# A change to a kernel

A Trainium2 kernel in raw Bass. Each change is traced through the code before it is run; then its result is given, and at the end why.

## The inputs

From the reference program:

~~~python
D_MODEL = 1024
BATCH = 1
SEQ = 256
DEPTH = 2
CHUNK = 64
N_MIXERS = 2
POOL_WINDOWS = (2, 4, 8, 16)
N_POOL_GROUPS = len(POOL_WINDOWS)
POOL_GROUP_DIM = D_MODEL // N_POOL_GROUPS
HEAD_DIM = 64
N_HEADS = D_MODEL // HEAD_DIM
Q_BLOCK = 128
D_FF_DENSE = ((8 * D_MODEL // 3 + 127) // 128) * 128
N_EXPERTS = 8
TOP_K = 2
D_FF_EXPERT = 7 * D_MODEL // 2
RMS_EPS = 1e-6
N_POOL_LAYERS = (DEPTH + 1) // 2
N_ATTN_LAYERS = DEPTH // 2
N_DENSE_LAYERS = (DEPTH + 1) // 2
N_MOE_LAYERS = DEPTH // 2
NEG_INF = -1e30
kernel_name = "hybrid_pool_fox_moe_trunk"
_drawn_inputs = setup_inputs
def setup_inputs(seed: int = 0) -> dict:
    key = jax.random.key(seed)
    ks = jax.random.split(key, 16)
    D, H = D_MODEL, N_HEADS
    def nrm(k, shape, fan_in):
        return jax.random.normal(k, shape, jnp.float32) * (fan_in ** -0.5)
    x = jax.random.normal(ks[0], (BATCH, SEQ, D), jnp.float32)
    norm_g = 1.0 + 0.05 * jax.random.normal(ks[1], (DEPTH, 4, D), jnp.float32)
    pool_w = nrm(ks[2], (N_POOL_LAYERS, N_POOL_GROUPS, POOL_GROUP_DIM, POOL_GROUP_DIM), POOL_GROUP_DIM)
    pool_scale = 1.0 + 0.1 * jax.random.normal(ks[3], (N_POOL_LAYERS, D), jnp.float32)
    attn_w_in = nrm(ks[4], (N_ATTN_LAYERS, D, 3 * D + H), D)
    attn_b_f = 3.0 + 0.5 * jax.random.normal(ks[5], (N_ATTN_LAYERS, H), jnp.float32)
    attn_w_out = nrm(ks[6], (N_ATTN_LAYERS, D, D), D)
    ffn_w_gate = nrm(ks[7], (N_DENSE_LAYERS, D, D_FF_DENSE), D)
    ffn_w_up = nrm(ks[8], (N_DENSE_LAYERS, D, D_FF_DENSE), D)
    ffn_w_down = nrm(ks[9], (N_DENSE_LAYERS, D_FF_DENSE, D), D_FF_DENSE)
    moe_w_router = nrm(ks[10], (N_MOE_LAYERS, D, N_EXPERTS), D)
    moe_w_gate = nrm(ks[11], (N_MOE_LAYERS, N_EXPERTS, D, D_FF_EXPERT), D)
    moe_w_up = nrm(ks[12], (N_MOE_LAYERS, N_EXPERTS, D, D_FF_EXPERT), D)
    moe_w_down = nrm(ks[13], (N_MOE_LAYERS, N_EXPERTS, D_FF_EXPERT, D), D_FF_EXPERT)
    return {"x": x, "norm_g": norm_g, "pool_w": pool_w, "pool_scale": pool_scale,
            "attn_w_in": attn_w_in, "attn_b_f": attn_b_f, "attn_w_out": attn_w_out,
            "ffn_w_gate": ffn_w_gate, "ffn_w_up": ffn_w_up, "ffn_w_down": ffn_w_down,
            "moe_w_router": moe_w_router, "moe_w_gate": moe_w_gate,
            "moe_w_up": moe_w_up, "moe_w_down": moe_w_down}
def setup_inputs(seed=0):
    import zlib
    import numpy as np
    out = dict(_drawn_inputs(seed))
    spreads = {}
    factors = {}
    for name, (base, spread) in spreads.items():
        noise = np.random.default_rng([zlib.crc32(name.encode()), seed]).standard_normal(out[name].shape)
        drawn = base * np.exp(spread * noise) if base else spread * noise
        out[name] = __import__('jax').numpy.asarray(drawn.astype(out[name].dtype))
    for name, factor in factors.items():
        out[name] = (out[name] * factor).astype(out[name].dtype)
    return out
~~~

## The kernel

This version passes the check below. Parts that the changes do not touch are left out, as marked.

~~~python
from contextlib import ExitStack, nullcontext
import numpy as np
import concourse.bass as bass
from concourse import mybir
P = 128
D = 1024
KB = D // P
T = 256
TB = T // P
HALF = 512
POOL_WINDOWS = (2, 4, 8, 16)
POOL_G = len(POOL_WINDOWS)
# ... lines 13 to 20 left out
E = 8
F_EXP = 3584
N_EG = F_EXP // HALF
# ... lines 24 to 34 left out
ROUND_UNITS = 6 * N_EG
PAIRS = E // 2
X_PAIRS = 4
# ... lines 38 to 45 left out
LAST_YG = 10
# ... lines 47 to 60 left out
    for tb in range(TB):
# ... lines 62 to 65 left out
    for tb in range(TB):
# ... lines 67 to 74 left out
    for tb in range(TB):
# ... lines 76 to 83 left out
def is_pair(p, n):
    return isinstance(p, int) and p == n
# ... lines 86 to 89 left out
def trunk(nc, x_d, norm_g, pool_w, pool_scale, w_in, b_f, w_out, ffn_gate, ffn_up, ffn_down,
# ... lines 91 to 98 left out
    with ExitStack() as ctx:
        def sb(name, shape, dt=f32):
            return ctx.enter_context(nc.sbuf_tensor(name, shape, dt))
        def sem(name):
            return ctx.enter_context(nc.semaphore(name))
        with nc.sbuf_tensor("order", [P, 8], f32) as order, nc.sbuf_tensor("order_i", [P, 8], u32) as order_i:
# ... lines 105 to 108 left out
        root_t = sb("root_t", [P, 8, TB])
        rstd = sb("rstd", [P, 8, TB])
        gain_t6 = sb("gain_t6", [P, KB])
        bf = sb("bf", [H, 1])
        with nc.sbuf_tensor("raw_lo", [P, RAW_SLOTS, UNIT], f32r) as raw_lo:
# ... lines 114 to 117 left out
        xn = sb("xn", [P, TB, D])
        with nc.sbuf_tensor("x_t", [P, KB, T], f32) as x_t:
            pass
        with nc.sbuf_tensor("h_e", [P, 2, KB, P], f32r) as h_e:
            pass
        h_hi = sb("h_hi", [P, KB, T], f32r)
        with nc.sbuf_tensor("raw_h", [P, UNIT], f32) as raw_h:
            pass
        with nc.sbuf_tensor("raw_h_lo", [P, UNIT], f32r) as raw_h_lo:
            pass
        with nc.sbuf_tensor("pool_y", [P, TB, D], f32) as pool_y:
            pass
        h_lo = sb("h_lo", [P, KB, T], f32r)
        with nc.sbuf_tensor("o_hi", [P, KB, T], f32r) as o_hi:
            pass
        y = sb("y", [P, TB, D])
        with nc.sbuf_tensor("gain", [P, 2, D], f32) as gain:
# ... lines 135 to 141 left out
        with nc.sbuf_tensor("aT_b2", [P, HALF], f32) as aT_b2:
# ... lines 143 to 145 left out
        with nc.sbuf_tensor("small_w", [P, KB, H + E], f32) as small_w:
# ... lines 147 to 152 left out
        with nc.sbuf_tensor("bands", [P, POOL_G, 3 * P], f32) as bands, \
                nc.sbuf_tensor("scale", [P, D], f32) as scale:
            pass
        with ExitStack() as attn:
            def sa(name, shape, dt=f32):
                return attn.enter_context(nc.sbuf_tensor(name, shape, dt))
            with nc.sbuf_tensor("w_hi_q", [P, UNIT], f32r) as w_hi_q:
# ... lines 160 to 172 left out
            with nc.sbuf_tensor("w_hi_h", [P, UNIT], f32r) as w_hi_h:
                pass
            head_row = sa("head_row", [LO_ROW + H, H, P], f32r)
            with nc.sbuf_tensor("silu_w", [P, HALF], f32) as silu_w, nc.sbuf_tensor("act_w", [P, HALF], f32) as act_w, \
                    nc.sbuf_tensor("aT_hi_w", [P, HALF], f32r) as aT_hi_w, \
                    nc.sbuf_tensor("aT_lo_w", [P, HALF], f32r) as aT_lo_w:
                pass
            with nc.sbuf_tensor("h_whole", [P, KB, T], f32) as h_whole:
                pass
            o_lo = sa("o_lo", [P, KB, T], f32r)
            with nc.sbuf_tensor("norm_rows", [KB, P], f32) as norm_rows, nc.sbuf_tensor("ident8", [KB, KB], f32) as ident8:
                pass
            with nc.sbuf_tensor("w_hi_v", [P, UNIT], f32r) as w_hi_v:
# ... lines 186 to 189 left out
        ye = sb("ye", [P, D])
# ... lines 191 to 213 left out
        with nc.sbuf_tensor("raw_extra_lo", [P, EXTRA_SLOTS - 1, UNIT], f32r) as raw_extra_lo:
            pass
        raw_extra = sb("raw_extra", [P, EXTRA_SLOTS - 1, UNIT])
        bank = [ctx.enter_context(nc.psum_tensor(f"bank{i}", [P, HALF], f32)) for i in range(8)]
# ... lines 218 to 223 left out
        def last_out(tb, half):
            return bank[(3, 5, 6, 7)[2 * tb + half]][:, :]
# ... lines 226 to 229 left out
        b_used = sem("b_used")
# ... lines 231 to 253 left out
        sqrt_done = sem("sqrt_done")
        gain_in = [sem("gain_in0"), sem("gain_in1")]
        out_in = sem("out_in")
        sq_done = sem("sq_done")
# ... lines 258 to 264 left out
        yg_done = sem("yg_done")
        x_done = sem("x_done")
# ... lines 267 to 299 left out
        pairs_done = sem("pairs_done")
        gates_done = sem("gates_done")
        rank_copied = sem("rank_copied")
        sel_done = sem("sel_done")
        gT_psum = sem("gT_psum")
        gT_done = sem("gT_done")
# ... lines 306 to 312 stand in the diff
        last_psum = sem("last_psum")
        down_half = sem("down_half")
        sel_ready = sem("sel_ready")
        pool_step = sem("pool_step")
        landed, on_slot = [], [0] * RAW_SLOTS
        for u in range(MOE_U0):
# ... lines 319 to 329 left out
        def of_a(j):
            return j if j < ROUND_UNITS else j + ROUND_UNITS
# ... lines 332 to 384 left out
        def b_cols(s):
            return D if s < N_BG - 1 else HALF
        def j_gate_b(s):
            return ROUND_UNITS + (0, 8, 20, 32)[s]
        def j_up_b(s):
            return ROUND_UNITS + (4, 12, 24, 34)[s]
        def j_down_b(s):
            return ROUND_UNITS + (16, 28, 36, 40)[s]
        def used_b(p, j):
            return p * (2 * ROUND_UNITS) + 2 * (j - ROUND_UNITS + 1)
        def sq_at(n, tb):
            if n == 0:
                return tb + 1
            if n == 7:
                return 20 + 2 * tb + 2
            before, pre = 2 + 6 * ((n - 1) // 2), n % 2 == 0
            if n < 3 or n > 4:
                return before + (4 + tb + 1 if pre else 2 * tb + 2)
            return before + 3 * tb + (3 if pre else 2)
# ... lines 404 to 412 left out
            return t[:, 4 * (b % 2):4 * (b % 2) + 4, (b // 2) * P:(b // 2 + 1) * P]
        def h_at(phase, b):
            return tb_of(b) + 1 if phase == 1 else 2 + 4 * (phase - 2) + b + 1
        def tb_of(b):
            return b // 2
        def input_bank(phase, b):
# ... lines 419 to 424 stand in the diff
            def rows(w, first, blocks, col, n):
                return w[first * P:(first + blocks) * P, col:col + n].rearrange("(b p) n -> p b n", p=P)
            def row_pairs(w, first):
                return w[first * P:(first + 2) * P, :].rearrange("(p b) n -> p (b n)", b=2)[:, None, :]
            def load(u, src, n):
                if u >= RAW_SLOTS:
                    sp.wait_ge(unit_used, u - RAW_SLOTS + 1)
                sp.dma_start(part(raw, u % RAW_SLOTS, n), src).then_inc(raw_in[u % RAW_SLOTS], 16)
            for tb in range(TB):
                sp.dma_start(x[:, tb, :], x_d[0, tb * P:(tb + 1) * P, :]).then_inc(x_in[tb], 16)
            sp.dma_start(bands[:, :, :], bands_d).then_inc(bands_in, 16)
            load(0, pool_w[0].rearrange("g (b p) n -> p (g b) n", p=P), FG)
            sp.dma_start(scale[:, :], pool_scale.to_broadcast([P, D])).then_inc(scale_in, 16)
            sp.dma_start(gain[:, 1, :], norm_g[0, 1:2, :].to_broadcast([P, D])).then_inc(pool_gain_in, 16)
            sp.dma_start(consts[:, :], consts_d).then_inc(consts_in, 16)
            sp.dma_start(gain_t[:, :], norm_g[0, 2, :].rearrange("(k p) -> p k", p=P),
# ... lines 441 to 443 left out
            sp.dma_start(small_w[:, :, 0:H],
                         w_in[0, :, 3 * D:3 * D + H].rearrange("(k p) n -> p k n", p=P)).then_inc(small_in, 16)
            sp.dma_start(small_w[:, :, H:H + E],
                         w_router[0].rearrange("(k p) n -> p k n", p=P)).then_inc(small_in, 16)
            sp.dma_start(gain_t6[:, :], norm_g[1, 2, :].rearrange("(k p) -> p k", p=P),
                         allow_slow_non_contiguous=True).then_inc(small_in, 16)
            sp.dma_start(bf[:, :], b_f.rearrange("o h -> h o")).then_inc(small_in, 16)
            for s in range(1, N_FS):
# ... lines 452 to 455 left out
                for i in range(units_f(s - 1)):
                    load(u_down(s - 1) + i, rows(ffn_down[0], f_block(s - 1) + 2 * i, 2, 0, D), D)
            for i in range(2):
                load(u_down(LAST_FS) + i, rows(ffn_down[0], f_block(LAST_FS) + 2 * i, 2, 0, D), D)
            for i in range(4):
                load(V_U0 + i, rows(w_in[0], 4 * (i % 2), 4, 2 * D + (i // 2) * HALF, HALF), HALF)
            for j in range(H // 2):
                u = QK_U0 + j
                sp.wait_ge(unit_used, u - RAW_SLOTS + 1)
                for i in range(2):
                    sp.dma_start(part(raw, u % RAW_SLOTS, T)[:, :, i * P:(i + 1) * P],
                                 rows(w_in[0], 0, KB, i * D + j * P, P)).then_inc(raw_in[u % RAW_SLOTS], 16)
            for i in range(4):
                load(OUT_U0 + i, rows(w_out[0], 2 * i, 2, 0, D), D)
            def matrix(w, e):
                return w[0, bass.ds(e, 1), :, :].rearrange("a k n -> (a k) n")
            def raw_free(p, j):
                pair, at = divmod(j, PAIR_UNITS)
                if at < ROUND_UNITS:
                    sp.wait_ge(unit_used, p * ROUND_UNITS + (pair * ROUND_UNITS + MOE_U0 + at + 1))
                else:
                    sp.wait_ge(b_used, p * (2 * ROUND_UNITS) + (pair * 2 * ROUND_UNITS + used_b(0, at)))
            def load_e(p, j, src, n):
# ... lines 479 to 481 left out
                elif EXPERT_RING[j] < RAW_SLOTS:
                    sp.wait_ge(unit_used, MOE_U0 - RAW_SLOTS + EXPERT_RING[j] + 1)
                else:
                    sp.wait_ge(*[(unit_used, OUT_U0), (unit_used, OUT_U0 + 1), (unit_used, MOE_U0), (x_done, 6),
                                 (x_done, 6)][EXPERT_RING[j] - RAW_SLOTS])
                sp.dma_start(blocks_of(raw_slot(s), n), src).then_inc(raw_in[s], 16)
            def expert_a(p, e, ahead=0):
                at = ahead * 2 * ROUND_UNITS
                gate_e, up_e, down_e = matrix(moe_gate, e), matrix(moe_up, e), matrix(moe_down, e)
                for s in range(-1, N_BG):
                    if s < N_BG - 1:
                        n, blocks = b_cols(s + 1), KB // units_b(s + 1)
                        for u in range(units_b(s + 1)):
                            load_e(p, at + j_gate(s + 1) + u, rows(gate_e, blocks * u, blocks, (s + 1) * D, n), n)
# ... lines 496 to 498 left out
                    if s < N_BG - 1:
                        for u in range(units_b(s + 1)):
                            load_e(p, at + j_up(s + 1) + u, rows(up_e, blocks * u, blocks, (s + 1) * D, n), n)
# ... lines 502 to 504 left out
            def expert_b(p, e):
                gate_e, up_e, down_e = matrix(moe_gate, e), matrix(moe_up, e), matrix(moe_down, e)
                for s in range(-1, N_BG):
                    if s < N_BG - 1:
                        n, blocks = b_cols(s + 1), KB // units_b(s + 1)
                        for u in range(units_b(s + 1)):
                            load_e(p, j_gate_b(s + 1) + u, rows(gate_e, blocks * u, blocks, (s + 1) * D, n), n)
                        for u in range(units_b(s + 1)):
                            load_e(p, j_up_b(s + 1) + u, rows(up_e, blocks * u, blocks, (s + 1) * D, n), n)
# ... lines 514 to 516 left out
            def of_table(at):
                return sp.value_load(rtab_i[0:1, bass.ds(at, 1)], min_val=0, max_val=E - 1)
            expert_a(0, 0)
            sp.wait_ge(rtab_done, 1)
            pairs = sp.value_load(rtab_i[0:1, 0:1], min_val=PAIRS, max_val=PAIRS + X_PAIRS)
            with sp.Fori(0, pairs) as p:
# ... lines 523 to 534 stand in the diff
                sc.wait_ge(raw_in[source], arrived)
                if used is not None:
                    sc.wait_ge(unit_used, used)
                nc.scalar.activation(to, raw_slot(source), ACT.Copy).then_inc(hi_ready, 1)
            def hi(u):
                split_hi(hi_slot(u), slot_of(u), landed[u], hi_free(u))
            def squares(n, tb):
                if n:
                    sc.wait_ge(x_done, n - 2 + tb + 1)
                if n == 6 and tb == 1:
                    sc.wait_ge(x_front, 1)
                    sc.wait_ge(sq_done, sq_at(6, 0))
                nc.scalar.activation(ye[:, :] if n == 6 else xn[:, tb, :], x[:, tb, :], ACT.Square,
                                     accum_out=sums[:, n, tb, 0:1]).then_inc(sq_done, 1)
            def post_squares(n, tb, source, ready, squared, after=None):
                sc.wait_ge(*ready)
                for half in range(2):
                    if half == 1 and after is not None:
                        sc.wait_ge(yg_done, after)
                    nc.scalar.activation(squared(tb, half), source(tb, half), ACT.Square,
                                         accum_out=sums[:, n, tb, half:half + 1]).then_inc(sq_done, 1)
            def in_xn(tb, half):
                return xn[:, tb, half * HALF:(half + 1) * HALF]
# ... lines 558 to 561 left out
            def input_hi(phase, blocks=range(TB)):
                for b in [2 * tb + i for tb in blocks for i in range(2)]:
                    sc.wait_ge(tr_done, 4 * phase + b + 1)
                    nc.scalar.activation(input_part(h_hi, phase, b), bank_blocks(phase, b),
                                         ACT.Copy).then_inc(h_hi_done, 1)
            def gained(k, columns, tb):
                return nc.scalar.activation(h_whole[:, k, tb * P:(tb + 1) * P], columns, ACT.Copy, scale=gain_t[:, k:k + 1])
            def pooled_squares(tb):
                for half in range(2):
                    sc.wait_ge(y_done, 2 * tb + half + 1)
                    nc.scalar.activation(in_v(tb, half), in_y(tb, half), ACT.Square,
                                         accum_out=sums[:, 1, tb, half:half + 1]).then_inc(sq_done, 1)
            def dense_hi(tb):
# ... lines 575 to 577 left out
                tok = slice(tb * P, (tb + 1) * P)
                nc.scalar.activation(h_hi[:, :, tok], h_whole[:, :, tok], ACT.Copy).then_inc(h_hi_done, 1)
# ... lines 580 to 586 left out
            for half in range(2):
                cols = slice(half * HALF, (half + 1) * HALF)
                nc.scalar.activation(xn[:, 0, cols], x[:, 0, cols], ACT.Copy, scale=rstd[:, 0, 0:1]).then_inc(xn_half, 1)
# ... lines 590 to 593 left out
            for b in (2, 3):
                sc.wait_ge(tr_done, b + 1)
                for i in range(4):
                    k = 4 * (b - 2) + i
                    step = nc.scalar.activation(h_whole[:, k, P:T], bank[b][:, i * P:(i + 1) * P], ACT.Copy,
# ... lines 599 to 620 left out
            nc.scalar.activation(wf2[:, :, 0:H], small_w[:, :, 0:H], ACT.Copy).then_inc(small_hi, 1)
            def silu_dense(s, tb):
# ... lines 623 to 631 left out
                else:
                    nc.scalar.activation(silu_d[tb][:, :], bank[tb][:, :], ACT.Silu,
                                         scale=rstd[:, 2, tb:tb + 1]).then_inc(silu_done, 1)
            def aT_high(to, q):
                sc.wait_ge(aT_psum, q)
                nc.scalar.activation(to[:, :], bank[2][:, :], ACT.Copy).then_inc(aT_hi_done, 1)
            def aT_high_dense(s, tb):
# ... lines 639 to 644 left out
                nc.scalar.activation(aT_dense(s, tb)[0][:, :], bank[2 + tb][:, :], ACT.Copy).then_inc(aT_hi_done, 1)
# ... lines 646 to 680 left out
            for half in range(2):
                sc.wait_ge(unit_used, V_U0 + half + 3)
                for tb in range(TB):
                    nc.scalar.activation(v[:, tb, half * HALF:(half + 1) * HALF], bank[4 + 2 * tb + half][:, :],
                                         ACT.Copy).then_inc(v_done, 1)
                if half == 0:
                    hi(QK_U0 + 1)
            def pT_copy(j):
                for i in range(2):
# ... lines 690 to 692 left out
                    nc.scalar.activation(pT[:, i, :], bank[4 + i][:, 0:3 * P], ACT.Copy).then_inc(pT_done, 1)
            def out_hi(j):
                sc.wait_ge(o_psum, j + 1)
                nc.scalar.activation(o_hi[:, j, :], bank[6][:, 0:T], ACT.Copy).then_inc(o_hi_done, 1)
            for j in range(H // 2):
# ... lines 698 to 701 left out
                nc.scalar.activation(qk[:, 0:T], bank[0][:, 0:T], ACT.Copy, scale=HD ** -0.5).then_inc(q_done, 1)
# ... lines 703 to 719 left out
            nc.scalar.activation(root_t[:, 6, 1:2], root_t[:, 7, 0:1], ACT.Sqrt).then_inc(sqrt_done, 1)
            post_squares(5, 0, attn_out, (y0_psum, 3), in_xn, after=7)
            for half in range(2):
                sc.wait_ge(*((out_half, 1), (unit_used, MOE_U0))[half])
                nc.scalar.activation(in_xn(1, half), attn_out(1, half), ACT.Square,
                                     accum_out=sums[:, 5, 1, half:half + 1]).then_inc(sq_done, 1)
                if half == 0:
                    sc.wait_ge(sq_done, sq_at(5, 1) - 1)
                    nc.scalar.activation(root_t[:, 6, 0:1], sums[:, 5, 1, 0:1], ACT.Copy, scale=1.0 / D,
                                         bias=EPS).then_inc(mean_done, 1)
            sc.wait_ge(mean_done, 1)
            sc.wait_ge(sq_done, sq_at(5, 1))
            nc.scalar.activation(root_t[:, 5, 0:1], sums[:, 5, 1, 1:2], ACT.Sqrt, scale=1.0 / D,
                                 bias=root_t[:, 6, 0:1]).then_inc(sqrt_done, 1)
            def residual_copied(tb):
                for b in (2 * tb, 2 * tb + 1):
                    sc.wait_ge(tr_done, 4 * 3 + b + 1)
                    nc.scalar.activation(input_part(x_t, 3, b), bank_blocks(3, b), ACT.Copy).then_inc(x_t_done, 1)
# ... lines 738 to 740 left out
            sc.wait_ge(sq_done, sq_at(6, 1))
            sc.wait_ge(x_done, 6)
            nc.scalar.activation(root_t[:, 5, :], sums[:, 6, :, 0], ACT.Sqrt, scale=1.0 / D,
                                 bias=root_t[:, 7, 0:1]).then_inc(sqrt_done, 1)
            for j in range(1, 3):
                hi(MOE_U0 + j)
            def he_hi(p, ahead=0):
                for i in range(2):
                    sc.wait_ge(he_psum, p * 3 + (3 * ahead + i + 1))
                    nc.scalar.activation(h_e[:, 0, 4 * i:4 * i + 4, :], bank_blocks(3, 6 + i),
                                         ACT.Copy).then_inc(he_hi_done, 1)
# ... lines 752 to 755 left out
            nc.scalar.activation(root_t[:, 7, 1:2], consts[:, C_ONES:C_ONES + 1], ACT.Silu)
            pairs = [None]
            def pair(p):
                def hi_e(j):
                    split_hi(w_hi[:, (MOE_U0 + j) % SPLIT_SLOTS, :], moe_slot(of_a(j)), moe_landed(p, of_a(j)),
                             p * ROUND_UNITS + (MOE_U0 + j - SPLIT_SLOTS + 1))
                def used(j):
                    return p * ROUND_UNITS + (MOE_U0 + j + 1)
# ... lines 764 to 782 left out
                for s in range(N_BG):
                    hi_to(min(before_transpose(s) + 2, ROUND_UNITS - 1))
                    aT_high_a(s, 0)
                    if s == 1:
                        sc.wait_ge(gT_psum, p * 2 + 1)
                        nc.scalar.activation(gselT[:, :], bank[3][:, 0:T], ACT.Copy).then_inc(gT_done, 1)
                    if s < N_BG - 1:
                        hi_to(last_gate(s + 1) + 2)
                        silu_halves(s + 1)
                        hi_to(j_down(s, 0) + 3)
                        aT_high_a(s, 1)
                sc.wait_ge(he_psum, p * 3 + 3)
# ... lines 795 to 801 stand in the diff
                    sc.wait_ge(act_done, q0 + (N_EG + s))
                    nc.scalar.activation(silu[:, 0:n], bank[0][:, 0:n], ACT.Silu).then_inc(silu_done, 1)
                    if s == 0:
                        sc.wait_ge(gT_psum, p * 2 + 2)
                        nc.scalar.activation(gselT[:, :], bank[3][:, 0:T], ACT.Copy).then_inc(gT_done, 1)
                if is_pair(p, PAIRS - 1):
                    sc.wait_ge(pairs_done, 1)
                    pairs[0] = pair_count(sc, rtab_i)
                with pair_follows(sc, p, pairs):
# ... lines 811 to 818 stand in the diff
            for p in range(PAIRS):
                pair(p)
            with sc.If(pairs[0] > PAIRS):
                with sc.Fori(PAIRS, pairs[0]) as p:
                    pair(p)
            sc.wait_ge(sqrt_done, 3)
            nc.scalar.activation(root_t[:, 6, 1:2], root_t[:, 7, 0:1], ACT.Sqrt).then_inc(sqrt_done, 1)
# ... lines 826 to 833 stand in the diff
            nc.scalar.activation(root_t[:, 5, :], root_t[:, 0, :], ACT.Sqrt).then_inc(sqrt_done, 1)
        @block.vector
        def _(ve):
            steps = [0]
            def link(ins):
                steps[0] += 1
# ... lines 840 to 847 left out
            def lo_half(u, half):
                cols = slice(half * (UNIT // 2), (half + 1) * (UNIT // 2))
# ... lines 850 to 854 left out
            def root(n, first, blocks=1):
                m, m4, r, t, p = (root_t[:, i, first:first + blocks] for i in range(5))
                total = sums[:, n, first:first + blocks, 0]
                ve.wait_ge(sq_done, sq_at(n, first + blocks - 1))
                if n % 2:
                    link(nc.vector.tensor_tensor(total, total, sums[:, n, first:first + blocks, 1], ALU.add))
                nc.vector.tensor_scalar(m4, total, 0.25 / D, 0.25 * EPS, ALU.mult, ALU.add)
                link(nc.vector.tensor_scalar(m, total, 1.0 / D, EPS, ALU.mult, ALU.add))
                link(nc.vector.tensor_scalar(r.bitcast(i32), m.bitcast(i32), -0.5, float(0x5F3759DF),
                                             ALU.mult, ALU.add))
                for scaled, op in ((m, "newton"), (m4, None)):
                    if blocks == 1:
# ... lines 867 to 873 left out
                link(nc.vector.tensor_tensor(p, p, t, ALU.mult))
                last = nc.vector.scalar_tensor_tensor(rstd[:, n, first:first + blocks], p, -15.0 / 16, r,
                                                      ALU.add, ALU.mult)
                if n == 2:
                    last.then_inc(rstd_done, 1)
                elif n == 0 and first == 0:
# ... lines 880 to 886 stand in the diff
                if n % 2:
# ... lines 888 to 893 stand in the diff
                if blocks == 1:
                    link(nc.vector.scalar_tensor_tensor(t, r, half_m, r, ALU.mult, ALU.mult))
                else:
                    link(nc.vector.tensor_tensor(t, r, r, ALU.mult))
                    link(nc.vector.tensor_tensor(t, t, half_m, ALU.mult))
                link(nc.vector.scalar_tensor_tensor(rstd[:, n, first:first + blocks], t, 1.5, r, ALU.add, ALU.mult))
            def gain_landed(n):
                ve.wait_ge(gain_in[n % 2], 16 * (n // 2 - (1 if n % 2 == 0 else 0)))
            def norm_x(n, tb):
                gain_landed(n)
                nc.vector.scalar_tensor_tensor(xn[:, tb, :], x[:, tb, :], rstd[:, n, tb:tb + 1],
                                               gain[:, n % 2, :], ALU.mult, ALU.mult).then_inc(xn_done, 1)
            def add_normed(n, tb, scaled):
                nc.vector.scalar_tensor_tensor(x[:, tb, :], scaled[:, tb, :], rstd[:, n, tb:tb + 1], x[:, tb, :],
                                               ALU.mult, ALU.add).then_inc(x_done, 1)
            def scale_bank(n, tb, to, source, ready, beside):
# ... lines 910 to 912 left out
                else:
                    ve.wait_ge(sq_done, sq_at(n, tb))
                for half in (1, 0):
                    cols = slice(half * HALF, (half + 1) * HALF)
                    if beside and half == 0:
                        ve.wait_ge(sq_done, sq_at(n, tb) - 1)
                    nc.vector.tensor_tensor(to[:, tb, cols], source(tb, half), gain[:, n % 2, cols],
                                            ALU.mult).then_inc(yg_done, 1)
                yg[0] += 2
            def scaled_ready():
                ve.wait_ge(yg_done, yg[0])
            yg = [0]
            def input_lo(phase, blocks=range(TB)):
                for b in [2 * tb + i for tb in blocks for i in range(2)]:
# ... lines 927 to 931 left out
            nc.vector.memset(root_t[:, 7, 0:1], EPS).then_inc(eps_done, 1)
            def add_halves(tb):
                for half in range(2):
                    cols = slice(half * HALF, (half + 1) * HALF)
                    nc.vector.scalar_tensor_tensor(x[:, tb, cols], pool_y[:, tb, cols], rstd[:, 1, tb:tb + 1], x[:, tb, cols],
                                                   ALU.mult, ALU.add).then_inc((x_half, x_done)[half], 1)
            def dense_lo(tb):
                ve.wait_ge(h_hi_done, h_at(1, 2 * tb))
                tok = slice(tb * P, (tb + 1) * P)
# ... lines 941 to 952 left out
            for half in range(2):
                cols = slice(half * HALF, (half + 1) * HALF)
                nc.vector.tensor_scalar(xn[:, 1, cols], x[:, 1, cols], rstd[:, 0, 1:2], None, ALU.mult).then_inc(xn_half1, 1)
            def pooled(tb):
                for half in range(2):
                    ve.wait_ge(*((pool_psum, tb + 1), ((y0_psum, 1), (unit_used, 1))[tb])[half])
                    cols = slice(half * HALF, (half + 1) * HALF)
# ... lines 960 to 964 left out
                    step = nc.vector.tensor_tensor(pool_y[:, tb, cols], y[:, tb, cols], gain[:, 1, cols], ALU.mult)
                step.then_inc(yg_done, 1)
# ... lines 967 to 1114 left out
            tie, key, place, small, base, cap, big, incl, more, shift, first = (ctab[:, i, :] for i in range(11))
# ... lines 1116 to 1127 left out
            def scaled_half(half):
                cols = slice(half * HALF, (half + 1) * HALF)
                ve.wait_ge(sq_done, sq_at(5, 1) - 1 + half)
                nc.vector.tensor_tensor(v[:, 1, cols], attn_out(1, half), gain[:, 1, cols],
                                        ALU.mult).then_inc(yg_done, 1)
                yg[0] += 1
            def added_half(half):
                cols = slice(half * HALF, (half + 1) * HALF)
                scaled_ready()
                nc.vector.scalar_tensor_tensor(x[:, 1, cols], v[:, 1, cols], rstd[:, 5, 1:2], x[:, 1, cols], ALU.mult,
                                               ALU.add).then_inc((x_front, x_done)[half], 1)
# ... lines 1139 to 1150 left out
            nc.vector.tensor_tensor(xn[:, 1, :], x[:, 1, :], gain[:, 0, :], ALU.mult).then_inc(xn_done, 1)
            nc.vector.tensor_tensor(xn[:, 0, HALF:D], x[:, 0, HALF:D], gain[:, 0, HALF:D], ALU.mult).then_inc(xn_done, 1)
# ... lines 1153 to 1186 left out
            def shares():
# ... lines 1188 to 1193 left out
                link(nc.vector.tensor_scalar(small, place, float(PAIRS), None, ALU.is_ge))
            def shares_rest():
                link(nc.vector.tensor_scalar(cap, small, float(CAP_B - CAP), float(CAP), ALU.mult, ALU.add))
                link(nc.vector.scalar_tensor_tensor(base, small, float(CAP - PAIRS * (CAP + CAP_B)), base,
# ... lines 1198 to 1200 left out
                nc.vector.tensor_scalar(rtab_i[:, 0:1], incl[0:1, E - 1:E], float(PAIRS), None,
# ... lines 1202 to 1207 left out
            def order_table():
# ... lines 1209 to 1213 left out
                nc.vector.tensor_copy(rtab_i[:, 1:1 + PAIRS], order_i[0:1, 0:PAIRS])
                nc.vector.tensor_scalar(rtab_i[:, 1 + PAIRS:1 + PAIRS + X_PAIRS], rtab[:, :], float(E - 1), None, ALU.min)
                nc.vector.tensor_copy(rtab_i[:, 1 + PAIRS + X_PAIRS:1 + 2 * PAIRS + X_PAIRS],
                                      order_i[0:1, PAIRS:2 * PAIRS]).then_inc(rtab_done, 1)
            pairs = [None]
            def pair(p):
                def lo_e(j):
                    split_lo(w_hi[:, (MOE_U0 + j) % SPLIT_SLOTS, :], moe_slot(of_a(j)),
                             p * ROUND_UNITS + (MOE_U0 + j + 1 - WHOLE_UNITS))
                def used(j):
                    return p * ROUND_UNITS + (MOE_U0 + j + 1)
                def accumulate(scattered):
                    for tb in range(TB):
                        for half in range(2):
                            cols = slice(half * HALF, (half + 1) * HALF)
# ... lines 1229 to 1244 left out
                if is_pair(p, 0):
# ... lines 1246 to 1252 left out
                for s in range(N_BG):
                    lo_to(min(before_transpose(s) + 2, ROUND_UNITS - 1))
                    aT_low(p * N_EG + (N_FG + 2 * s + 1))
                    if is_pair(p, 0) and s == 0:
# ... lines 1257 to 1262 left out
                ve.wait_ge(unit_used, used(ROUND_UNITS - 1))
                nc.vector.tensor_copy(ye[:, HALF:D], bank[5][:, :]).then_inc(ye_dve, 1)
                ve.wait_ge(acc_done, p * 8 + 2)
                accumulate(p * 8)
                for s in range(N_BG):
                    n = b_cols(s) // 2
                    ve.wait_ge(silu_done, q0 + (N_EG + s + 1))
                    ve.wait_ge(b_used, used_b(p, j_up_b(s) + units_b(s) - 1))
                    ve.wait_ge(aT_psum, q0 + (N_EG + s))
                    nc.vector.tensor_tensor(act[:, 0:n], silu[:, 0:n], bank[1][:, 0:n], ALU.mult).then_inc(act_done, 1)
                    ve.wait_ge(aT_psum, q0 + (N_EG + s + 1))
                    if s > 1:
                        ve.wait_ge(b_used, used_b(p, j_down_b(s - 2) + units_b(s - 2) - 1))
# ... lines 1276 to 1281 stand in the diff
                    lo_e(ROUND_UNITS + 1)
                    lo_e(ROUND_UNITS + 2)
                    ve.wait_ge(acc_done, p * 8 + 6)
                    accumulate(p * 8 + 4)
                with pair_follows(ve, p, pairs):
                    lo_e(ROUND_UNITS + 3)
            for p in range(PAIRS):
                pair(p)
            with ve.If(pairs[0] > PAIRS):
                with ve.Fori(PAIRS, pairs[0]) as p:
# ... lines 1292 to 1313 stand in the diff
            def three(out, a_hi, a_lo, b_hi, b_lo, first, last):
                mm(out, a_hi, b_hi, start=first, stop=False)
                mm(out, a_hi, b_lo, start=False, stop=False)
                return mm(out, a_lo, b_hi, start=False, stop=last)
            def keep_warm(n, source=ident, to=bank[0]):
                for _ in range(n):
# ... lines 1320 to 1323 left out
            def input_transposed(phase, tb):
                if phase > 1:
                    pe.wait_ge(xn_done, 2 * (phase - 2) + tb + 1)
                source = x if phase == 1 else xn
                for i in range(2):
                    if phase == 1:
                        pe.wait_ge((x_half, x_done)[i], tb + 1)
# ... lines 1331 to 1341 left out
            def pooled_band(tb, k, source):
                at = tb * P if source == 0 else T
                return mm(bank[2 * tb + k // 4][:, (k % 4) * P:(k % 4 + 1) * P], xn[:, source, k * P:(k + 1) * P],
# ... lines 1345 to 1357 left out
            def pool_mixed(tb, groups):
                tok = slice(tb * P, (tb + 1) * P)
# ... lines 1360 to 1381 left out
            def ffn_first(u, to, tb, blocks):
                weights_u = part(raw, u, FG)
                tok = slice(tb * P, (tb + 1) * P)
                for k in blocks:
# ... lines 1386 to 1576 left out
            def residual_transposed(tb):
                for i in range(2):
                    if tb == 1:
                        keep_warm(WARM[2 + 2 * i])
                    pe.wait_ge(*((x_done, 5), (x_done, 5), (x_front, 1), (x_done, 6))[2 * tb + i])
# ... lines 1582 to 1619 left out
            def weights_e(p, j, n):
                s = (MOE_U0 + j) % SPLIT_SLOTS
                pe.wait_ge(lo_ready, p * ROUND_UNITS + (MOE_U0 + j + 1 - WHOLE_UNITS))
                return part(w_hi, s, n), blocks_of(lo_slot(moe_slot(of_a(j))), n)
            def expert_in(p, j, s, banks, units, tokens=None):
                n = b_cols(s)
                for u in units:
                    if tokens is not None and u in (0, 2):
                        pe.wait_ge(he_lo_done, tokens + u // 2)
                    hi, lo = weights_e(p, j + u, n)
                    for i in range(UNIT // n):
                        k = u * (UNIT // n) + i
                        for h in range(halves_a(s)):
                            cols = slice(h * HALF, (h + 1) * HALF)
# ... lines 1634 to 1639 left out
            pairs = [None]
            def pair(p):
# ... lines 1642 to 1645 left out
                def in_b(j, s, to):
                    units, n = units_b(s), b_cols(s) // 2
                    for u in range(units):
                        w = raw_b(j + u, 2 * n)
                        for i in range(KB // units):
                            k = u * (KB // units) + i
                            for t in range(2):
                                step = mm(to[t * CAP_B:(t + 1) * CAP_B, 0:n], h_b[:, k, :], w[:, i, t * n:(t + 1) * n],
                                          start=(k == 0), stop=(k == KB - 1))
                                if i == KB // units - 1:
                                    step.then_inc(b_used, 1)
                def down_b(s, some=None):
                    units = units_b(s)
                    for u in some or range(units):
                        w = raw_b(j_down_b(s) + u, D)
                        for i in range(2):
                            g, m = divmod(2 * u + i, units)
                            for t in range(2):
# ... lines 1664 to 1667 left out
                                if i == 1:
                                    step.then_inc(b_used, 1)
# ... lines 1670 to 1683 left out
                def down_a(s, h):
                    pe.wait_ge(aT_lo_done, q0 + (2 * s + h + 1))
                    for i in range(2):
                        hi, lo = weights_e(p, j_down(s, h) + i, D)
                        for half in range(2):
                            cols = slice(half * HALF, (half + 1) * HALF)
                            for f in range(2):
                                blk = slice((2 * i + f) * P, (2 * i + f + 1) * P)
# ... lines 1692 to 1710 left out
                    expert_in(p, j_up(s + 1), s + 1, up_bank, range(units))
                    down_a(s, 1)
                act_halves(N_BG - 1, 0)
                gather(p * 2 + 3, CAP_B)
                down_a(N_BG - 1, 0)
                pe.wait_ge(silu_done, q0 + N_EG)
# ... lines 1717 to 1723 stand in the diff
                    for half in range(2):
                        mm(bank[4 + 2 * tb + half][:, :], gselT[:, tb * P:(tb + 1) * P],
                           ye[:, half * HALF:(half + 1) * HALF], start=True, stop=True).then_inc(sc_psum, 1)
                in_b(j_up_b(0), 0, bank[1])
                gates_transposed(p * 2 + 2)
                def act_transposed(s):
                    pe.wait_ge(act_done, q0 + (N_EG + s + 1))
# ... lines 1731 to 1734 left out
                def old_sums():
                    pe.wait_ge(gT_done, p * 2 + 2)
                    for tb in range(TB):
                        for half in range(2):
                            cols = slice(half * HALF, (half + 1) * HALF)
                            mm(last_out(tb, half), ident, y[:, tb, cols], start=True, stop=False)
                if is_pair(p, PAIRS - 1):
                    pe.wait_ge(pairs_done, 1)
                    pairs[0] = pair_count(pe, rtab_i)
                for s in range(N_BG - 1):
                    if s == N_BG - 2 and pairs[0] is not None:
                        with pe.If(pairs[0] < p + 2):
# ... lines 1747 to 1757 left out
                act_transposed(N_BG - 1)
                down_b(N_BG - 2, range(2, 4))
                with pair_follows(pe, p, pairs):
                    gather(p * 2 + 4, CAP)
                pe.wait_ge(aT_lo_done, q0 + ELEMENTWISE)
                down_b(N_BG - 1)
# ... lines 1764 to 1770 stand in the diff
                            rows_t = slice(half * CAP_B, (half + 1) * CAP_B)
                            mm(bank[4 + 2 * tb + half][:, :], gselT[rows_t, tb * P:(tb + 1) * P], ye[rows_t, 0:HALF],
                               start=True, stop=True).then_inc(sc_psum, 1)
            for p in range(PAIRS):
                pair(p)
# ... lines 1776 to 1782 stand in the diff
                    rows_t = slice(half * CAP_B, (half + 1) * CAP_B)
                    mm(last_out(tb, half), gselT[rows_t, tb * P:(tb + 1) * P], ye[rows_t, 0:HALF], start=False,
                       stop=True).then_inc(last_psum, 1)
        @block.gpsimd
        def _(po):
            free = {3: (x_done, 2), 4: (x_done, 2), 5: (x_done, 4), 6: (xn_done, 2), 7: (he_lo_done, 2)}
            for n in range(3, 8):
                po.wait_ge(*free[n])
                po.dma_start(gain[:, n % 2, :],
                             norm_g[n // 4, n % 4:n % 4 + 1, :].to_broadcast([P, D])).then_inc(gain_in[n % 2], 16)
                if n == 6:
                    po.wait_ge(gain_in[0], 32)
                    po.wait_ge(x_done, 5)
                    nc.gpsimd.tensor_tensor(xn[:, 0, 0:HALF], x[:, 0, 0:HALF], gain[:, 0, 0:HALF],
# ... lines 1797 to 1807 left out
            nc.gpsimd.tensor_scalar(shift, more, float(CAP + CAP_B), float(PAIRS * (CAP + CAP_B)), ALU.mult,
# ... lines 1809 to 1836 left out
            for tb in range(TB):
                for i, to in enumerate((gsel, sel2)):
# ... lines 1839 to 1842 left out
            for tb in range(TB):
                for i, to in enumerate((gsel, sel2)):
# ... lines 1845 to 1851 left out
            pairs = po.value_load(rtab_i[0:1, 0:1], min_val=PAIRS, max_val=PAIRS + X_PAIRS)
            factor = rstd[:, 6, :, None].to_broadcast([P, TB, P])
            with po.Fori(0, pairs) as p:
# ... lines 1855 to 1897 left out
~~~

## The check

Each version is built for the chip and then run in the instruction-level simulator with its race detector on. The run must end, and the outputs must be finite and agree with the reference within bounds. A version can fail by a data race, a semaphore race, a deadlock, NaN or inf, wrong values, a read of memory that it has not written, or a refusal by the build. The simulator fills memory that was never written with NaN and refuses most reads of bytes that still belong to an earlier tile.

## Change 1, to the kernel above

~~~diff
--- before.py
+++ after.py
@@ -306,7 +306,7 @@
         he_psum = sem("he_psum")
         he_hi_done = sem("he_hi_done")
         he_lo_done = sem("he_lo_done")
-        ye_act = sem("ye_act")
+        ye_low = sem("ye_low")
         ye_dve = sem("ye_dve")
         sc_psum = sem("sc_psum")
         acc_done = sem("acc_done")
@@ -419,6 +419,8 @@
             return (3, 7, 1, 2)[b] if phase == 3 and b < 4 else b
         def bank_blocks(phase, b):
             return bank[input_bank(phase, b)][:, :].rearrange("p (b n) -> p b n", n=T if phase == 0 else P)
+        out_parts = [(0, slice(0, HALF // 2)), (0, slice(HALF // 2, HALF)), (0, slice(HALF, D)),
+                     (1, slice(0, HALF)), (1, slice(HALF, D))]
         block = ctx.enter_context(nc.Block())
         @block.sync
         def _(sp):
@@ -523,12 +525,10 @@
                 expert_b(p, of_table(p + (1 + PAIRS + X_PAIRS)))
                 with sp.If(p < pairs - 1):
                     expert_a(p, of_table(p + 2), 1)
-            for tb in range(TB):
-                for half in range(2):
-                    cols = slice(half * HALF, (half + 1) * HALF)
-                    sp.wait_ge(x_done, 2 * 3 + 2 * tb + half + 1)
-                    sp.dma_start(out_d[0, tb * P:(tb + 1) * P, cols], x[:, tb, cols]).then_inc(out_in, 16)
-            sp.wait_ge(out_in, 16 * 2 * TB)
+            for n, (tb, cols) in enumerate(out_parts):
+                sp.wait_ge(x_done, 2 * 3 + n + 1)
+                sp.dma_start(out_d[0, tb * P:(tb + 1) * P, cols], x[:, tb, cols]).then_inc(out_in, 16)
+            sp.wait_ge(out_in, 16 * len(out_parts))
         @block.scalar
         def _(sc):
             def split_hi(to, source, arrived, used):
@@ -795,7 +795,7 @@
                 nc.scalar.activation(h_b[:, :, :], bank[6][:, :].rearrange("p (k c) -> p k c", c=CAP_B),
                                      ACT.Copy).then_inc(h_b_done, 1)
                 sc.wait_ge(unit_used, used(ROUND_UNITS - 1))
-                nc.scalar.activation(ye[:, 0:HALF], bank[4][:, :], ACT.Copy).then_inc(ye_act, 1)
+                nc.scalar.activation(ye[:, 0:HALF], bank[4][:, :], ACT.Copy).then_inc(ye_low, 1)
                 for s in range(N_BG):
                     n = b_cols(s) // 2
                     sc.wait_ge(b_used, used_b(p, j_gate_b(s) + units_b(s) - 1))
@@ -811,8 +811,9 @@
                     hi_e(ROUND_UNITS)
                     he_hi(p, 1)
                     hi_e(ROUND_UNITS + 1)
-                sc.wait_ge(b_used, used_b(p, 2 * ROUND_UNITS - 1))
-                nc.scalar.activation(ye[:, 0:HALF], bank[4][:, :], ACT.Copy).then_inc(ye_act, 1)
+                if not is_pair(p, PAIRS - 1):
+                    sc.wait_ge(b_used, used_b(p, 2 * ROUND_UNITS - 1))
+                    nc.scalar.activation(ye[:, 0:HALF], bank[4][:, :], ACT.Copy).then_inc(ye_low, 1)
                 with pair_follows(sc, p, pairs):
                     hi_e(ROUND_UNITS + 2)
                     hi_e(ROUND_UNITS + 3)
@@ -826,8 +827,6 @@
             for tb in range(TB):
                 for half in range(2):
                     sc.wait_ge(last_psum, 2 * tb + half + 1)
-                    if half == 1:
-                        sc.wait_ge(yg_done, LAST_YG + 2 * tb + 1)
                     nc.scalar.activation(in_y(tb, half), last_out(tb, half), ACT.Square,
                                          accum_out=sums[:, 7, tb, half:half + 1]).then_inc(sq_done, 1)
             sc.wait_ge(mean_done, 2)
@@ -880,7 +879,7 @@
                     last.then_inc(first_rstd, 1)
                 else:
                     link(last)
-            def quick_root(n, first, blocks, sqrt_at, mean=False):
+            def quick_root(n, first, blocks, sqrt_at, mean=False, meanwhile=None):
                 m, half_m, r, t, s = (root_t[:, i, first * (blocks > 1):first * (blocks > 1) + blocks] for i in (0, 1, 2, 3, 5))
                 total = sums[:, n, first:first + blocks, 0]
                 ve.wait_ge(sq_done, sq_at(n, first + blocks - 1))
@@ -888,6 +887,8 @@
                     link(nc.vector.tensor_tensor(total, total, sums[:, n, first:first + blocks, 1], ALU.add))
                 if mean:
                     nc.vector.tensor_scalar(m, total, 1.0 / D, EPS, ALU.mult, ALU.add).then_inc(mean_done, 1)
+                if meanwhile is not None:
+                    meanwhile()
                 link(nc.vector.tensor_scalar(half_m, total, -0.5 / D, -0.5 * EPS, ALU.mult, ALU.add))
                 ve.wait_ge(sqrt_done, sqrt_at)
                 link(nc.vector.reciprocal(r, s))
@@ -1276,6 +1277,8 @@
                     nc.vector.tensor_copy(aT_bs[s % 2][:, 0:n], bank[2][:, 0:n]).then_inc(aT_lo_done, 1)
                 if is_pair(p, PAIRS - 1):
                     pairs[0] = pair_count(ve, rtab_i)
+                    ve.wait_ge(b_used, used_b(p, 2 * ROUND_UNITS - 1))
+                    nc.vector.tensor_copy(ye[:, 0:HALF], bank[4][:, :]).then_inc(ye_low, 1)
                 with pair_follows(ve, p, pairs):
                     lo_e(ROUND_UNITS)
                     he_lo(p, 1)
@@ -1292,22 +1295,19 @@
                     pair(p)
             assert yg[0] == LAST_YG
             gain_landed(7)
-            for tb in range(TB):
-                for half in (1, 0):
-                    cols = slice(half * HALF, (half + 1) * HALF)
-                    ve.wait_ge(last_psum, 2 * tb + half + 1)
-                    if half == 0:
-                        ve.wait_ge(sq_done, sq_at(7, tb) - 1)
-                    nc.vector.tensor_tensor(xn[:, tb, cols], last_out(tb, half), gain[:, 1, cols],
-                                            ALU.mult).then_inc(yg_done, 1)
+            def last_scaled(tb, half):
+                cols = slice(half * HALF, (half + 1) * HALF)
+                ve.wait_ge(sq_done, sq_at(7, tb) - 1 + half)
+                nc.vector.tensor_tensor(xn[:, tb, cols], last_out(tb, half), gain[:, 1, cols],
+                                        ALU.mult).then_inc(yg_done, 1)
+            for tb, half in ((0, 0), (0, 1), (1, 0)):
+                last_scaled(tb, half)
             yg[0] += 4
-            quick_root(7, 0, TB, 5, True)
+            quick_root(7, 0, TB, 5, True, lambda: last_scaled(1, 1))
             scaled_ready()
-            for tb in range(TB):
-                for half in range(2):
-                    cols = slice(half * HALF, (half + 1) * HALF)
-                    nc.vector.scalar_tensor_tensor(x[:, tb, cols], xn[:, tb, cols], rstd[:, 7, tb:tb + 1],
-                                                   x[:, tb, cols], ALU.mult, ALU.add).then_inc(x_done, 1)
+            for tb, cols in out_parts:
+                nc.vector.scalar_tensor_tensor(x[:, tb, cols], xn[:, tb, cols], rstd[:, 7, tb:tb + 1],
+                                               x[:, tb, cols], ALU.mult, ALU.add).then_inc(x_done, 1)
         @block.tensor
         def _(pe):
             mm = nc.tensor.matmul
@@ -1717,7 +1717,7 @@
                 pe.wait_ge(h_b_done, p + 1)
                 in_b(j_gate_b(0), 0, bank[0])
                 pe.wait_ge(act_done, q0 + N_EG)
-                pe.wait_ge(ye_act, p * 2 + 1)
+                pe.wait_ge(ye_low, p * 2 + 1)
                 pe.wait_ge(ye_dve, p + 1)
                 pe.wait_ge(gT_done, p * 2 + 1)
                 for tb in range(TB):
@@ -1764,7 +1764,7 @@
                 with pair_follows(pe, p, pairs):
                     pe.wait_ge(silu_done, q0 + ELEMENTWISE)
                     expert_in(p, ROUND_UNITS + j_gate(0), 0, gate_bank, range(2), p * 2 + 3)
-                    pe.wait_ge(ye_act, p * 2 + 2)
+                    pe.wait_ge(ye_low, p * 2 + 2)
                     pe.wait_ge(gT_done, p * 2 + 2)
                     for tb in range(TB):
                         for half in range(2):
@@ -1776,7 +1776,7 @@
             with pe.If(pairs[0] > PAIRS):
                 with pe.Fori(PAIRS, pairs[0]) as p:
                     pair(p)
-            pe.wait_ge(ye_act, pairs[0] * 2)
+            pe.wait_ge(ye_low, pairs[0] * 2)
             pe.wait_ge(gT_done, pairs[0] * 2)
             for tb in range(TB):
                 for half in range(2):
~~~

### Trace

1. The diff, hunk by hunk.
 - The semaphore `ye_act` becomes `ye_low`.
 - `out_parts` lists five (tb, columns) pieces.
 - The output DMA loop runs over `out_parts`, with waits on `x_done` and `out_in`.
 - ACT's first copy of `bank[4]` into `ye[:, 0:HALF]` increments `ye_low`.
 - ACT's second copy is skipped when `is_pair(p, PAIRS - 1)`.
 - ACT's final squares lose the wait on `yg_done`.
 - `quick_root` gains a `meanwhile` callback.
 - DVE in pair 3 waits on `b_used` and copies `bank[4]` into `ye[:, 0:HALF]`, incrementing `ye_low`.
 - The DVE tail: `last_scaled` waits on `sq_done`, its order changes, and x is updated in five pieces.
 - PE's three `ye_act` waits become `ye_low` waits.

2. Count of `ye_low`. PAIRS = E // 2 = 4. For p = 0 ACT gives 1 and 2, and PE waits for p*2+1 = 1 and p*2+2 = 2. For p = 2 the values are 5 and 6. For p = 3 ACT gives 7 and DVE gives 8. In the dynamic pairs, `is_pair` is false because p is not an int, so ACT gives 9 and 10 for p = 4. The last wait, `pe.wait_ge(ye_low, pairs[0] * 2)`, is 8 for four pairs and 10 for five. Every count is supplied.

3. Two engines now increment one semaphore. Can a wait be met by the wrong increment? ACT's seventh precedes PE's wait for 7. PE then does the scatter, and only later the `down_b` matmuls that bring `b_used` to its final value. `used_b(p, 2 * ROUND_UNITS - 1)` with ROUND_UNITS = 42 is 84p + 84, which is 336 at p = 3: all 42 units at two increments each, so the last matmul of the pair. DVE's eighth waits for that, so it follows the seventh. ACT's ninth waits for `unit_used` at `used(ROUND_UNITS - 1)` of p = 4. PE reaches that only after its wait for 8 in `pair_follows`. The increments 7, 8 and 9 form a chain through PE.

4. Memory of the moved copy. Does DVE's write of `ye[:, 0:HALF]` collide with the scatter that reads the first half's `ye`? That scatter is issued on PE before the B-expert's down matmuls, and the Trainium skill's tensor-engine page states that matmuls start and complete in program order. `b_used` at 336 therefore covers it, and through PE's wait for 7 it also covers ACT's earlier write. The next ACT write of `ye` is the ninth increment's, ordered in step 3. The later readers, the scatter in `pair_follows` and the tail, both wait for 8. A VectorE read of PSUM into fp32 SBUF is legal.

5. `bank[4]` itself. `old_sums` and the tail write `last_out`, which is banks 3, 5, 6 and 7. The next scatter into `bank[4]` waits for `ye_low`. Which banks `gate_bank` names is in left-out lines, but `expert_in` already ran ahead of the `ye` wait beside ACT's copy, so its exposure is the same with DVE reading.

6. Can the earlier DVE wait close a cycle? DVE now stands at `b_used` 336 before `lo_e(ROUND_UNITS)` and `he_lo(p, 1)`. PE's path to 336 needs `aT_lo_done` at q0 + ELEMENTWISE, given by the DVE loop above the wait, and B weights whose loads precede `expert_a(..., 1)` on the SP queue. `gather(p * 2 + 4, CAP)` also stands in that path and its body is left out; the visible users of the ahead tokens, `expert_in(..., p * 2 + 3)` and its `he_lo_done` wait, come after `down_b(N_BG - 1)`. No visible wait of PE before 336 depends on DVE's later work.

7. What ACT loses by skipping the copy. With four pairs ACT reaches the Sqrt preload earlier; it writes `root_t[:, 6, 1:2]` and the squares still wait for `last_psum`. With five pairs ACT reaches `hi_e(ROUND_UNITS + 2)`, which has its own raw and `unit_used` waits. A p = 4 silu copy needs PE's p = 4 gate result, and PE got there after `act_transposed` waited on the last act. That order survives.

8. Tail banks. `sq_at(7, 0)` = 22 and `sq_at(7, 1)` = 24. `last_scaled` waits are 22-1+0 = 21, then 22, then 23, then 24. ACT starts from 20 and increments 21, 22, 23, 24 in the order banks 3, 5, 6, 7. So DVE reads each bank after ACT finished with it, and the removed `yg_done` wait, which kept ACT off a bank DVE read first, has nothing left to guard. Each ACT read follows its `last_psum`, so DVE inherits PE's completion.

9. What else did the removed waits protect? ACT writes squares into `in_y`; the last printed reader of `y` is `old_sums` on PE, which precedes every `last_psum`. DVE's writes to `xn` were ordered by `last_psum` and still are, through `sq_done`. `gain_landed(7)` still precedes them.

10. `quick_root` with the callback. It waits for 24, adds the two sums through `link`, writes `m` with `mean_done`, then runs `last_scaled(1, 1)`, whose wait for 24 is already met. `half_m` reads `total` after the same `link` as before. ACT's Sqrt waits on `mean_done` 2 and does not need DVE's later work. `yg[0] += 4` gives 14, and `yg_done` goes from 10 to 14 with four `last_scaled` calls, so `scaled_ready` passes.

11. The output. `x_done` stands at 6 and rises to 11 in five DVE updates: row block 0 columns 0-255, 256-511, 512-1023, then block 1 in halves. SP waits for 7 to 11 in the same order, each after the write of exactly its piece. All 2048 columns are covered once. `out_in` ends at 16*5 = 80, waited in full, so sharing it among DMAs gives no early reading.

12. Weighing. The riskiest new access is DVE's write of `ye[:, 0:HALF]` with the shared `ye_low`; `ve.wait_ge(b_used, used_b(p, 2 * ROUND_UNITS - 1))` closes both the memory and semaphore order. The left-out gather body and the detector's handling of dynamic branches leave a small doubt. The forecast is a pass.

Verdict before the run: it passes the check (chance of passing: 87 in 100).

### Result

The version passed the check. It also gave the right result on a Trainium2 chip.

## Why change 1 passed

A near version failed with a data race:

~~~text
PsumBankConflict: PSUM bank conflict (core 0): Activation READ(bank4) and the earlier DVE READ(bank4) both use PSUM bank 4, partitions 0-31, and nothing orders them: the earlier instruction is DVE instruction #727 and engine Activation is only synchronized with DVE instructions through #726.
Prior Instruction I-4016 : DVE TensorCopy wait:S[b_used]>=336 out=[dt.float32@ye_set+256:[[1024, 128], [1, 256]]] in=[dt.float32@bank4_set+256:[[512, 128], [1, 256]]]  update:S[ye_dve]++1
[cut]
~~~

From that version to this one (the hunks that bear on the fault; 9 others are left out):

~~~diff
--- before.py
+++ after.py
@@ -812,10 +812,7 @@
                     he_hi(p, 1)
                     hi_e(ROUND_UNITS + 1)
-                if is_pair(p, PAIRS - 1):
-                    sc.wait_ge(sqrt_done, 3)
-                    nc.scalar.activation(root_t[:, 6, 1:2], root_t[:, 7, 0:1], ACT.Sqrt).then_inc(sqrt_done, 1)
-                sc.wait_ge(b_used, used_b(p, 2 * ROUND_UNITS - 1))
-                n = HALF // 2 if is_pair(p, PAIRS - 1) else HALF
-                nc.scalar.activation(ye[:, 0:n], bank[4][:, 0:n], ACT.Copy).then_inc(ye_act, 1)
+                if not is_pair(p, PAIRS - 1):
+                    sc.wait_ge(b_used, used_b(p, 2 * ROUND_UNITS - 1))
+                    nc.scalar.activation(ye[:, 0:HALF], bank[4][:, :], ACT.Copy).then_inc(ye_low, 1)
                 with pair_follows(sc, p, pairs):
                     hi_e(ROUND_UNITS + 2)
@@ -1278,5 +1279,5 @@
                     pairs[0] = pair_count(ve, rtab_i)
                     ve.wait_ge(b_used, used_b(p, 2 * ROUND_UNITS - 1))
-                    nc.vector.tensor_copy(ye[:, HALF // 2:HALF], bank[4][:, HALF // 2:HALF]).then_inc(ye_dve, 1)
+                    nc.vector.tensor_copy(ye[:, 0:HALF], bank[4][:, :]).then_inc(ye_low, 1)
                 with pair_follows(ve, p, pairs):
                     lo_e(ROUND_UNITS)
@@ -1295,12 +1296,13 @@
             assert yg[0] == LAST_YG
             gain_landed(7)
-            for tb in range(TB):
-                for half in range(2):
-                    cols = slice(half * HALF, (half + 1) * HALF)
-                    ve.wait_ge(last_psum, 2 * tb + half + 1)
-                    nc.vector.tensor_tensor(xn[:, tb, cols], last_out(tb, half), gain[:, 1, cols],
-                                            ALU.mult).then_inc(yg_done, 1)
+            def last_scaled(tb, half):
+                cols = slice(half * HALF, (half + 1) * HALF)
+                ve.wait_ge(sq_done, sq_at(7, tb) - 1 + half)
+                nc.vector.tensor_tensor(xn[:, tb, cols], last_out(tb, half), gain[:, 1, cols],
+                                        ALU.mult).then_inc(yg_done, 1)
+            for tb, half in ((0, 0), (0, 1), (1, 0)):
+                last_scaled(tb, half)
             yg[0] += 4
-            quick_root(7, 0, TB, 5, True)
+            quick_root(7, 0, TB, 5, True, lambda: last_scaled(1, 1))
             scaled_ready()
             for tb, cols in out_parts:
~~~

The easiest place to break is `bank[4]` at the end of pair 3. In the near version both engines waited for the same `b_used` value. ACT then read `bank[4][:, 0:n]` with n = 256, while DVE read `bank[4][:, HALF // 2:HALF]`.

The message names the DVE TensorCopy, which waits for `b_used` >= 336, reads 256 columns of bank4 and updates `ye_dve`. The ACT instruction is cut; it is likely that half copy. A shared wait orders both engines after PE but not against each other, and disjoint columns do not help. The message says that both use the bank and that nothing orders them; the Trainium skill's PSUM page adds that two engines on one bank and quadrant collide, reads included and at disjoint columns too.

Here `if not is_pair(p, PAIRS - 1):` removes ACT's copy, and DVE alone reads the whole bank before incrementing `ye_low`. ACT's earlier read gave the seventh `ye_low`, which PE awaits before the work that brings `b_used` to 336. ACT's next such read, in a fifth pair, follows PE's wait for 8.

The tail could carry the same hazard: the near version's DVE waited only for `last_psum`, but what its ACT squares waited for is not printed. Here ACT's squares wait only for `last_psum`. `ve.wait_ge(sq_done, sq_at(7, tb) - 1 + half)` orders DVE after each square. Whether the near tail conflicted is not shown, since the message reports only bank4.

The trace in hindsight. The forecast was right. Steps 3 and 4 decided it: used_b(3, 83) = 252 + 84 = 336, and PE's waits for 7 and 8 order ACT, DVE and ACT again. Step 8 closes the tail with 21, 22, 23, 24. No step that the forecast rests on is false. Step 3's "the last matmul of the pair" is loose: it is the last of the B expert's weight matmuls, and when a pair follows, `expert_in` and the scatter in `pair_follows` come after it. Step 4 treats the copy mainly as a memory write and never sets ACT's and DVE's reads of `bank[4]` against each other as a bank conflict, though its chain orders them. Step 5 on `gate_bank` and step 6 on the gather rested on left-out lines. The pass settles step 6's question about a cycle for the run made; the five-pair branch stays open, since no text shows whether it was taken.

To carry over. When a PSUM copy is split between or moved to another engine, check that some wait orders the two engines against each other on that bank, because a shared wait on the producer and disjoint columns do not.
